# A change to a kernel

A Trainium2 kernel in Tile. Each change is traced through the code before it is run; then its result is given, and at the end why.

## The inputs

From the reference program:

~~~python
D_MODEL = 1024
BATCH = 1
SEQ = 1024
DEPTH = 2
DEC_BATCH = 8
DEC_SEQ = 16
PAST_LEN = 128
CHUNK = 64
N_A_LAYERS = DEPTH // 2
N_B_LAYERS = DEPTH - N_A_LAYERS
HG_EXPAND = 128
HG_HEADS = D_MODEL // HG_EXPAND
HG_K = HG_EXPAND
HG_V = D_MODEL // HG_HEADS
DA_HEADS = 8
DA_HEAD_DIM = D_MODEL // (2 * DA_HEADS)
DA_V_DIM = 2 * DA_HEAD_DIM
D_FF = 4 * D_MODEL
Q_BLOCK = 128
NORM_EPS = 1e-6
LAMBDA_STD = 0.1
kernel_name = 'yoco_hgrn2_diffattn_stream_step'
_drawn_inputs = setup_inputs
def setup_inputs(seed: int = 0) -> dict:
    key = jax.random.key(seed)
    ks = jax.random.split(key, 20)
    f32 = jnp.float32
    def w(k, shape, fan_in):
        return jax.random.normal(k, shape, f32) * (fan_in ** -0.5)
    def gain(k, shape):
        return 1.0 + 0.01 * jax.random.normal(k, shape, f32)
    return {
        'x_prompt': jax.random.normal(ks[0], (BATCH, SEQ, D_MODEL), f32),
        'x_sample': jax.random.normal(ks[1], (DEC_BATCH, DEC_SEQ, D_MODEL), f32),
        'cache_k': jax.random.normal(ks[2], (DEC_BATCH, PAST_LEN, DA_HEADS, 2, DA_HEAD_DIM), f32),
        'cache_v': jax.random.normal(ks[3], (DEC_BATCH, PAST_LEN, DA_HEADS, DA_V_DIM), f32),
        'state_hgrn': 0.5 * jax.random.normal(ks[4], (N_A_LAYERS, DEC_BATCH, HG_HEADS, HG_K, HG_V), f32),
        'norm_g': gain(ks[5], (DEPTH, 4, D_MODEL)),
        'w_hgrn_in': w(ks[6], (N_A_LAYERS, D_MODEL, 4 * D_MODEL), D_MODEL),
        'hgrn_lb_logits': 0.1 * jax.random.normal(ks[7], (N_A_LAYERS + 1, D_MODEL), f32),
        'hgrn_onorm_g': gain(ks[8], (N_A_LAYERS, D_MODEL)),
        'w_hgrn_out': w(ks[9], (N_A_LAYERS, D_MODEL, D_MODEL), D_MODEL),
        'kv_norm_g': gain(ks[10], (D_MODEL,)),
        'w_kv': w(ks[11], (D_MODEL, 2 * D_MODEL), D_MODEL),
        'w_dq': w(ks[12], (N_B_LAYERS, D_MODEL, D_MODEL), D_MODEL),
        'diff_lambda': LAMBDA_STD * jax.random.normal(ks[13], (N_B_LAYERS, 4, DA_HEAD_DIM), f32),
        'diff_subln_g': gain(ks[14], (N_B_LAYERS, DA_V_DIM)),
        'w_do': w(ks[15], (N_B_LAYERS, D_MODEL, D_MODEL), D_MODEL),
        'w_up': w(ks[16], (DEPTH, D_MODEL, D_FF), D_MODEL),
        'w_down': w(ks[17], (DEPTH, D_FF, D_MODEL), D_FF),
    }
def setup_inputs(seed=0):
    import zlib
    import numpy as np
    out = dict(_drawn_inputs(seed))
    spreads = {}
    factors = {'norm_g': 2.814,
     'hgrn_onorm_g': 7.478,
     'kv_norm_g': 5.824,
     'diff_lambda': 6.44,
     'diff_subln_g': 8.0}
    for name, (base, spread) in spreads.items():
        noise = np.random.default_rng([zlib.crc32(name.encode()), seed]).standard_normal(out[name].shape)
        drawn = base * np.exp(spread * noise) if base else spread * noise
        out[name] = __import__('jax').numpy.asarray(drawn.astype(out[name].dtype))
    for name, factor in factors.items():
        out[name] = (out[name] * factor).astype(out[name].dtype)
    return out
~~~

## The kernel

This version passes the check below. Parts that the changes do not touch are left out, as marked.

~~~python
import math
from contextlib import ExitStack
import concourse.bass as bass
import concourse.tile as tile
from concourse import mybir
from concourse.masks import make_identity
from concourse._compat import with_exitstack
F32 = mybir.dt.float32
F32R = mybir.dt.float32r
U8 = mybir.dt.uint8
BF16 = mybir.dt.bfloat16
AF = mybir.ActivationFunctionType
ALU = mybir.AluOpType
AX = mybir.AxisListType
PSUM = bass.MemoryType.PSUM
DRAM = bass.MemoryType.DRAM
P = 128
D = 1024
KT = D // P
NB = 9
NBP = 8
T = NB * P
TG = 384
NTG = T // TG
H = 8
# ... lines 26 to 28 left out
NP = NBP // 2
HT = NP * P
OPS = ("A11", "A12", "A22", "S1", "S2", "S3", "S4")
EPS = 1e-6
LEVELS = (1, 2, 4, 8, 16, 32, 64)
PIECES = ((0, 2, 1, 0, 1, 0), (1, 2, 1, 0, 2, 64), (2, 4, 2, 0, 2, 128), (4, 8, 4, 0, 4, 192),
          (8, 16, 8, 4, 8, 256), (8, 16, 8, 0, 4, 320), (16, 32, 16, 0, 16, 384))
BLOCKS = ((32, 512), (64, 576))
# ... lines 37 to 43 stand in the diff
FILL = (2, 0, 4, 0, 14)
AHEAD = 1
FIRST = (0, 1, 2, 3, 8, 4, 5, 6, 7)
# ... lines 47 to 52 left out
def view(ap, off, dims):
    return bass.AP(ap.tensor, ap.offset + off, [list(ap.ap[0])] + [list(d) for d in dims])
@with_exitstack
def tile_kernel(ctx, tc, x_prompt, x_sample, cache_k, cache_v, state_hgrn, norm_g, w_hgrn_in,
# ... lines 57 to 70 left out
    class Area:
        def __init__(self, stack, name, order="", **kw):
            self.stack, self.name, self.kw, self.pools, self.turns = stack, name, kw, {}, {}
            for tag in order.split():
                tag, _, n = tag.partition(":")
                if n:
                    self.turns[tag] = [0, int(n)]
                for i in range(int(n or 1)):
                    self.pool(tag + f"_{i}" * bool(n))
        def pool(self, tag):
            if tag not in self.pools:
                self.pools[tag] = self.stack.enter_context(
                    tc.tile_pool(name=f"{self.name}_{tag}", bufs=2, reuse_waits="tile", **self.kw))
            return self.pools[tag]
        def tile(self, shape, dtype, name, tag=None, **kw):
            tag = tag or name
            if tag in self.turns:
                i, n = self.turns[tag]
                self.turns[tag][0] = (i + 1) % n
                tag, kw = f"{tag}_{i}", dict(bufs=1)
            return self.pool(tag).tile(shape, dtype, tag=tag, name=name, **kw)
    cst = ctx.enter_context(tc.tile_pool(name="cst", bufs=1))
    glob = ctx.enter_context(tc.tile_pool(name="glob", bufs=1))
    dram = ctx.enter_context(tc.tile_pool(name="dram", bufs=1, space=DRAM))
# ... lines 95 to 101 stand in the diff
    def ps_aux(name):
        return ps[0].tile([P, 512], F32, tag="aux", name=name)
    def ps_wide(name):
        return ps[0].tile([P, 1024], F32, tag="wide", name=name)
    o_dr = [dram.tile([T, D], F32, tag=f"o{i}", name=f"o_dr{i}") for i in range(2)]
    h_dr = [dram.tile([T, D], F32, tag=f"h{i}", name=f"h_dr{i}") for i in range(3)]
    u_dr = [[dram.tile([NFP, P, HT], F32, tag=f"u{l}{c}", name=f"u_dr{l}{c}") for c in range(7)] for l in range(2)]
    us_dr = [[dram.tile([NFP, P, P], F32, tag=f"us{l}{c}", name=f"us_dr{l}{c}") for c in range(2)] for l in range(2)]
    t_dr = [[dram.tile([NFP, P, 512], F32, tag=f"td{l}{c}", name=f"t_dr{l}{c}") for c in range(2)] for l in range(2)]
    aTh = glob.tile([P, NB, KT, P], F32R, name="aTh")
    aTl = glob.tile([P, NB, KT, P], F32R, name="aTl")
    edge = ctx.enter_context(tc.tile_pool(name="edge", bufs=1, side="right"))
    edge.tile([P, 24], F32, name="edge")
    rings = [ExitStack()]
    wr = [Area(rings[0], "wr", "wst:2 whi:6 wlo:6", side="right")]
    def next_rings():
        rings[0].close()
        rings[0] = ExitStack()
        wr[0] = Area(rings[0], "wr", "wst:2 whi:6 wlo:6", side="right")
    pre = ctx.enter_context(ExitStack())
    prp = Area(pre, "pre", "mf raw tv mx e01 es  g0 jk ss rs_v rs_y rs_t "
               + " ".join(f"xb{b}" for b in reversed(range(NB))), side="right")
# ... lines 124 to 129 left out
    G_Q, G_KV, G_ON, G_SUB = 0, 8, 16, 24
    def load_w(src, a, n, gains=None, pool=None, sfx="", eng=None):
        pool = pool or wr[0]
        st = wr[0].tile([P, a, n], F32, tag="wst", name="wst", bufs=2)
# ... lines 134 to 139 left out
        lo = pool.tile([P, a, n], F32R, tag="wlo" + sfx, name="wlo", bufs=NW if not sfx else 1)
# ... lines 141 to 153 left out
        (eng or nc.vector).tensor_tensor(out=lo, in0=st, in1=hi.bitcast(F32), op=ALU.subtract)
        return hi, lo
    NW, NWO = 6, 5
    rsx = {}
    def rstd_of(ss, n, inv_d, pool, y=None):
        w = pool.tile([P, n], F32, tag="rs_v", name="rs_v", bufs=3)
        if y is None:
            y = pool.tile([P, n], F32, tag="rs_y", name="rs_y", bufs=3)
        t = pool.tile([P, n], F32, tag="rs_t", name="rs_t", bufs=3)
# ... lines 163 to 172 left out
    def sumsq(src, junk, pool):
        ss = pool.tile([P, 1], F32, tag="ss", name="ss", bufs=3)
        nc.scalar.activation(junk, src, AF.Square, accum_out=ss)
        return ss
    def bcast_gain(src, pool, bufs):
        g = pool.tile([P, D], F32, tag="gb", name="gb", bufs=bufs)
# ... lines 179 to 191 left out
    def half_T(src, hi, lo, tr=None, bank=None):
        tr = tr or (lambda o, i: nc.tensor.transpose(o, i, ident))
        pt = (bank or ps_aux)("pt").rearrange("p (k t) -> p k t", k=4)
        for k in range(4):
            tr(pt[:, k, :], src[:, k * P:(k + 1) * P])
        nc.scalar.copy(hi, pt)
        nc.vector.tensor_tensor(out=lo, in0=pt, in1=hi.bitcast(F32), op=ALU.subtract)
    def to_aT(a, b, psum=None, gain=None):
        for half in range(2):
# ... lines 201 to 215 left out
    def pre_norm(h, g2, junk, dst, pool, b):
        ss = sumsq(h, junk, pool)
# ... lines 218 to 240 left out
    def stats(blocks):
        ss = prp.tile([P, len(blocks)], F32, name="ss", bufs=4)
        for i, b in enumerate(blocks):
            jk = prp.tile([P, D], BF16, name="jk", bufs=1)
            nc.scalar.activation(jk, xb[b], AF.Square, accum_out=ss[:, i:i + 1])
        rs = rstd_of(ss, len(blocks), 1.0 / D, prp)
        for i, b in enumerate(blocks):
            rsx[b] = rs[:, i:i + 1]
    def norm_x(b):
        nc.vector.scalar_tensor_tensor(out=xb[b], in0=xb[b], scalar=rsx[b], in1=g0, op0=ALU.mult, op1=ALU.mult)
        to_aT(xb[b], b)
# ... lines 252 to 256 left out
    W0 = []
    g0 = prp.tile([P, D], F32, name="g0", bufs=1)
    for x in START.split():
        if x[0] == "x":
            load_x(int(x[1]))
        elif x[0] == "g":
# ... lines 263 to 268 stand in the diff
        elif x[0] == "r":
            r = 0
            for src in (hgrn_lb_logits[0:1], hgrn_lb_logits[1:2], norm_g[1:2, 0], kv_norm_g[None, :],
                        hgrn_onorm_g[0:1]):
                nc.sync.dma_start(out=raw[r:r + 8, :], in_=src.rearrange("o (a p) -> (o a) p", p=P))
                r += 8
            nc.sync.dma_start(out=raw[r:r + 1, :], in_=diff_subln_g)
        elif x[0] == "s":
# ... lines 277 to 280 left out
    for base, cm, st in ((0, 1, -16), (15, -1, 16)):
# ... lines 282 to 286 left out
    ssd = cst.tile([P, NBP, H], F32, name="ssd")
    rsd = cst.tile([P, NBP, H], F32, name="rsd")
# ... lines 289 to 292 left out
    gv = cst.tile([P, 33], F32, name="gv")
    mf = prp.tile([P, len(PIECES), 64], F32, name="mf", bufs=1)
    nc.gpsimd.memset(mf, 1.0)
    for li, (o, per, m, lo, hi, _) in enumerate(PIECES):
        v = mf[:, li, :].rearrange("p (j i) -> p j i", i=m)
        for base, cm, st in ((-lo, 1, -per), (hi - 1, -1, per)):
# ... lines 299 to 320 left out
    with ExitStack() as hs:
# ... lines 322 to 331 left out
        for h in range(H):
# ... lines 333 to 337 left out
            S = None
            for tg in range(NTG):
# ... lines 340 to 346 left out
                pf = ps_mm("pf")
# ... lines 348 to 361 left out
                V = hp.tile([P, 3, P], F32, name="V")
# ... lines 363 to 374 left out
                X = hp.tile([P, 3, 192], F32, name="X")
# ... lines 376 to 412 left out
                for c in range(3):
                    b = tg * 3 + c
                    cs = slice(c * P, (c + 1) * P)
                    smp = b == NBP
# ... lines 417 to 448 left out
                    else:
                        kt = hp.tile([P, P], F32, name="kt")
# ... lines 451 to 465 left out
                    if not smp:
# ... lines 467 to 475 left out
                        S = Sn
                        if b == NBP - 1:
                            nc.sync.dma_start(out=st_prompt[0, 0, h], in_=S)
                    else:
                        vh = hp.tile([P, P], F32R, name="vh", bufs=1)
                        vl = hp.tile([P, P], F32, tag="kt", name="vl")
                        nc.scalar.copy(vh, V[:, c, :])
                        nc.vector.tensor_tensor(out=vl, in0=V[:, c, :], in1=vh.bitcast(F32), op=ALU.subtract)
                        W1 = hp.tile([P, 2, 4, P], F32R, name="W1", bufs=1)
                        W2 = hp.tile([P, 4, P], F32R, name="W2", bufs=1)
# ... lines 486 to 497 left out
                        for q in range(2):
                            qr = slice(4 * q, 4 * q + 4)
                            own = slice(64 * q, 64 * q + 64)
                            nc.tensor.matmul(pw[:, qr, :], kst[:, q, :], W1[:, q], start=True, stop=False)
                            nc.tensor.matmul(pw[:, qr, :], kst[own, q, :], W2[own], start=False, stop=True)
                        nc.vector.tensor_tensor(out=Ss, in0=Ss, in1=pw, op=ALU.add)
                        nc.sync.dma_start(out=sto[h], in_=Ss)
    def out_weights(w, js, gains, pp):
        wv = w.rearrange("(k p) n -> p k n", p=P)
        W = {}
        for j in js:
            kr, nh = j % 4, j // 4
            W[kr, nh] = load_w(wv[:, 2 * kr:2 * kr + 2, nh * 512:(nh + 1) * 512], 2, 512, gains=gains and gains(kr),
                               eng=nc.gpsimd if gains is None else None, pool=pp if j >= NWO else None,
                               sfx=f"x{j}" if j >= NWO else "")
        return W
    def prepare(ob, b, o_src, osc, gain, pp, ts):
        nc.sync.dma_start(out=ob, in_=o_src[b * P:(b + 1) * P, :])
        rs = osc(ob, b, pp, ts)
        ov = ob.rearrange("p (h v) -> p h v", h=8)
        nc.vector.tensor_tensor(out=ov, in0=ov, in1=view(rs[:], 0, [(1, 8), (0, P)]), op=ALU.mult)
        to_aT(ob, b, ps_mm, gain)
    def out_half(o, W, nh, b):
        for k in range(KT):
            wt = W[k // 2, nh]
# ... lines 523 to 536 stand in the diff
                    prepare(block(b), b, o_src, osc, gain, pp, ts)
            order = LATE if early else range(NB)
            todo = [b for b in order if b not in early]
# ... lines 540 to 542 left out
            g1 = bcast_gain(g_post, pp, 2)
            g2 = bcast_gain(g_pre, pp, 2)
            done = set()
            for b in order:
                pm = ps_wide("pm")
                halves = [early[b]] if early.get(b) is not None else []
# ... lines 549 to 553 left out
                t = block(b) if b in early else blk[b]
                if early.get(b) is not None:
                    ss = ts.tile([P, 2], F32, name="ss", bufs=3)
                    for nh in range(2):
                        nc.scalar.activation(t[:, nh * 512:(nh + 1) * 512], halves[nh], AF.Square,
                                             accum_out=ss[:, nh:nh + 1])
                    nc.vector.tensor_tensor(out=ss[:, 0:1], in0=ss[:, 0:1], in1=ss[:, 1:2], op=ALU.add)
                    rs = rstd_of(ss[:, 0:1], 1, 1.0 / D, ts)
# ... lines 562 to 565 left out
                else:
                    rs = rstd_of(sumsq(pm, t, ts), 1, 1.0 / D, ts)
                    nc.vector.scalar_tensor_tensor(out=t, in0=pm, scalar=rs, in1=g1, op0=ALU.mult, op1=ALU.mult)
                hb = pp.tile([P, D], F32, tag="hb", name="hb", bufs=2)
                nc.sync.dma_start(out=hb, in_=h_old(b))
# ... lines 571 to 582 stand in the diff
        a11, a12, a21, a22 = e[:, 0:512], e[:, 512:D], o[:, 0:512], o[:, 512:D]
        tt = eng.tensor_tensor
        tt(out=a22, in0=a21, in1=a22, op=ALU.add)
        tt(out=a21, in0=a11, in1=a21, op=ALU.subtract)
        tt(out=a11, in0=a22, in1=a11, op=ALU.subtract)
        tt(out=a12, in0=a12, in1=a11, op=ALU.subtract)
        half_T(a11, aTh[:, j + NP, 0:4], aTl[:, j + NP, 0:4])
    def again(*a, **k):
        matmul(*a, skip_group_check=True, **k)
# ... lines 592 to 598 stand in the diff
            mk = {"A11": (0, 0), "A12": (0, 4), "S2": (NP, 0), "A22": (NP, 4)}
            def bank(tag):
                return B.tile([P, 512], F32, name=tag, bufs=1 if tag in "XU" else 3)
            def a_op(name, k):
                if name in mk:
                    o, k0 = mk[name]
                    return aTh[:, o:o + NP, k0 + k, :], aTl[:, o:o + NP, k0 + k, :]
                return SA[name][0][:, k, :], SA[name][1][:, k, :]
            def s_ops(name, src):
                n = name[1]
                SA[name] = h, lo = (R.tile([P, 4, HT], F32R, name=f"a{n}h", bufs=1),
                                    R.tile([P, 4, HT], F32R, name=f"a{n}l", bufs=1))
                for j in range(NP):
                    c = slice(j * P, (j + 1) * P)
                    half_T(src(j), h[:, :, c], lo[:, :, c], transpose, lambda n: bank("YZ"[j % 2]))
            def split(st, n, parts):
                a = L[0] if n % 3 == 2 else R
                h, lo = [a.tile([P, KT, 2 * P], F32R, name=f"s{n % 3}{x}", bufs=1) for x in "hl"]
                for r, c in parts:
                    nc.scalar.copy(h[:, r, c], st[:, r, c])
                    nc.vector.tensor_tensor(out=lo[:, r, c], in0=st[:, r, c], in1=h[:, r, c].bitcast(F32),
                                            op=ALU.subtract)
                return h, lo
            r0, r1, c0, c1, ca = slice(0, 4), slice(4, 8), slice(0, P), slice(P, 2 * P), slice(0, 2 * P)
            def load(i):
# ... lines 624 to 632 stand in the diff
                tt(out=b21, in0=b21, in1=b22, op=ALU.subtract)
            W = {"P1": ("A11", 0, 0, 0), "P2": ("A12", 0, 1, 0), "P3": ("S4", 0, 1, 1), "P4": ("A22", 1, 1, 0),
                 "P5": ("S1", 1, 0, 0), "P6": ("S2", 1, 1, 1), "P7": ("S3", 1, 0, 1)}
            def prod(out, name, sets, start):
                a, s, r, c = W[name]
                wh, wl = sets[s]
                cs = slice(c * P, (c + 1) * P)
                for k in range(4):
                    mm3(out, (wh[:, 4 * r + k, cs], wl[:, 4 * r + k, cs]), a_op(a, k), start and k == 0,
                        k == 3, matmul if start else again)
            add = nc.vector.tensor_tensor
            def relu2(c):
                nc.scalar.activation(c, c, AF.Relu)
# ... lines 646 to 648 left out
            def cell(tag="c"):
                if tag == "c0" or not L:
                    return R.tile([P, HT], F32, name="c0", bufs=1)
                return L[0].tile([P, HT], F32, name="c", bufs=7)
            def h_sums(i, c11, c12, c21, c22):
                s1, s2, s4 = cell(), cell(), cell("c0")
                add(out=s1, in0=c21, in1=c22, op=ALU.add)
                add(out=s2, in0=s1, in1=c11, op=ALU.subtract)
                add(out=c21, in0=c11, in1=c21, op=ALU.subtract)
                add(out=s4, in0=c12, in1=s2, op=ALU.subtract)
                for n, c in (("S1", s1), ("S2", s2), ("S3", c21), ("S4", s4)):
# ... lines 660 to 671 stand in the diff
                        prod(X, op, sets, True)
                        p1 = R.tile([P, HT], F32, name="p1", bufs=1)
                        nc.scalar.copy(p1, X)
# ... lines 675 to 693 stand in the diff
                        Y = bank("Y")
                        prod(Y, op, sets, True)
                        u2 = R.tile([P, HT], F32, name="u2", bufs=1)
                        add(out=u2, in0=Y, in1=p1, op=ALU.add)
                        if pend is not None:
                            h_sums(i - 1, **pend)
                    elif op == "P5":
                        Z = bank("Z")
# ... lines 702 to 716 stand in the diff
                        for k in range(KT):
                            mm3(U[:, 0:2 * P], aT_blk(k, NBP), (wh[:, k, :], wl[:, k, :]), k == 0, k == KT - 1, matmul)
                        hs = R.tile([P, 2 * P], F32, name="hs", bufs=1)
                        nc.scalar.activation(hs, U[:, 0:2 * P], AF.Relu)
                        nc.gpsimd.tensor_tensor(out=hs, in0=hs, in1=hs, op=ALU.mult)
                    elif op == "P3":
                        prod(Z, op, sets, False)
                        c = C["c12"] = cell()
                        add(out=c, in0=Z, in1=u2, op=ALU.add)
                        relu2(c)
                        store(c, "A12", i)
                        pt = U[:, 2 * P:4 * P]
                        for s in range(2):
                            transpose(pt[:, s * P:(s + 1) * P], hs[:, s * P:(s + 1) * P])
# ... lines 731 to 734 left out
                        if nx is not None:
                            tset = split(nx, 2 * i + 3, [(r1, ca), (r0, ca)])
                    elif op == "P4":
                        prod(Y, op, sets, False)
                        c = C["c21"] = cell()
                        add(out=c, in0=Y, in1=p1, op=ALU.add)
# ... lines 741 to 743 left out
    PASSES = (("P1", "A11", "B11", 0), ("P2", "A12", "B21", 1), ("P5", "S1", "T1", 0), ("P3", "S4", "B22", 1),
              ("P6", "S2", "T2", None), ("P7", "S3", "T3", None), ("P4", "A22", "T4", None))
    SUMS = {"T1": ("B11", "B12"), "T2": ("B22", "T1"), "T3": ("B22", "B12"), "T4": ("B21", "T2")}
    late, left = [], []
    def to_operand(b, y, bank):
        for c in range(2):
            half_T(y[:, c] if len(y.shape) > 2 else y[:, c * 512:(c + 1) * 512],
                   aTh[:, b, 4 * c:4 * c + 4], aTl[:, b, 4 * c:4 * c + 4], transpose, bank)
    rest = ExitStack()
    def mlp_down(l, g_post, h_old, h_new, last):
        wd = w_down[l].rearrange("(i s p) n -> s p i n", s=2, p=P)
# ... lines 755 to 761 stand in the diff
            ysm = R.tile([P, 2, 512], F32, name="ysm", bufs=1)
            gp = nc.gpsimd.tensor_tensor
            vt = nc.vector.tensor_tensor
            def s_bank(name):
                return B.tile([P, 512], F32, name="S", bufs=2)
            def split(h, lo, st):
                nc.scalar.copy(h, st)
                vt(out=lo, in0=st, in1=h.bitcast(F32), op=ALU.subtract)
            H_ITEMS = [(p, c) for p in range(7) for c in range(NC // 2 if p == 6 else NC)]
            H_ITEMS += [(7, j) for j in range(NP)]
            hraw, Hop, Sop = {}, {}, {}
            def h_load(n):
# ... lines 774 to 776 left out
                hraw[n] = st = L.tile([P, 2, HT] if p < 7 else [P, NFP // 2, P], F32, tag="hst", name="hst", bufs=3)
# ... lines 778 to 793 left out
                    st = R.tile([P, 2, P], F32, name="sst", bufs=2)
# ... lines 795 to 806 left out
                st = R.tile([P, 2, 512], F32, name="wst" + x, bufs=3 if x == "a" else 2)
# ... lines 808 to 819 left out
            def w_split(m):
# ... lines 821 to 829 left out
                Wop[p, c, n] = [R.tile([P, 2, 512], F32R, name=f"w{z}", bufs=4) for z in "hl"]
                split(*Wop[p, c, n], st)
            gain, step = [], [0]
            def finish(b, y):
                if not gain:
                    g = R.tile([P, 2, 512], F32, name="gb", bufs=1)
                    nc.sync.dma_start(out=g.rearrange("p a n -> p (a n)"), in_=g_post.broadcast_to([P, D]))
                    gain.append(g)
                hb = R.tile([P, 2, 512], F32, name="hb", bufs=2)
# ... lines 839 to 846 stand in the diff
                if last:
                    return
                jk = R.tile([P, 2, 512], BF16, name="jk", bufs=1)
                ss = sumsq(hb, jk, R)
                rs = rstd_of(ss, 1, 1.0 / D, R)
                if b >= NBP - 2 and b < NBP:
                    left.append((b, hf, rs))
# ... lines 854 to 859 stand in the diff
                elif p == "P2":
                    nc.scalar.copy(aE[:, 0, j], o)
                elif p == "P5":
                    nc.scalar.copy(aO[:, 1, j], o)
                elif p == "P3":
                    nc.scalar.copy(aE[:, 1, j], o)
                elif p == "P6":
                    vt(out=aO[:, 0, j], in0=aO[:, 0, j], in1=o, op=ALU.add)
                    vt(out=aE[:, 1, j], in0=aE[:, 1, j], in1=aO[:, 0, j], op=ALU.add)
                    gp(out=aO[:, 1, j], in0=aO[:, 1, j], in1=aO[:, 0, j], op=ALU.add)
                elif p == "P7":
                    vt(out=aO[:, 1, j], in0=aO[:, 1, j], in1=o, op=ALU.add)
                elif p == "P4":
                    vt(out=aO[:, 0, j], in0=aO[:, 0, j], in1=o, op=ALU.add)
# ... lines 874 to 882 left out
            for pi, (p, an, bn, sh) in enumerate(PASSES):
                new = p in ("P1", "P5", "P6", "P7")
                if new:
                    O = [B.tile([P, 512], F32, name="D", bufs=6) for _ in range(NP)]
                if p in ("P1", "P5"):
                    smp = s_bank("S")
                mm = matmul if new else again
                tail = p == "P4"
                for c in range(NC // 2 if tail else NC):
                    (ah, al), (bh, bl) = Hop[pi, c], Wop[pi, c, bn]
                    for j in range(NP):
                        js = slice(j * P, (j + 1) * P)
                        for q in range(2):
                            mm3(O[j], (ah[:, q, js], al[:, q, js]), (bh[:, q], bl[:, q]), new and c == 0 and q == 0,
                                c == NC - 1 and q == 1, mm)
                        if c == NC - 1:
                            evac(p, j, O[j])
                    if sh is not None:
                        (sh_, sl_), (wh, wl) = Sop[pi, c], Wop[pi, c, "B12" if p == "P5" else bn]
                        for q in range(2):
                            mm3(smp, (sh_[:, q], sl_[:, q]), (wh[:, q], wl[:, q]), new and c == 0 and q == 0,
# ... lines 904 to 907 left out
                    for _ in range(2 if p == "P5" else 1):
                        w_load(nw + 5)
                        w_split(nw + 4)
                        nw += 1
# ... lines 912 to 917 stand in the diff
                    nc.scalar.copy(ysm[:, p == "P3"], smp)
                if p == "P6":
                    todo = [(b, aE[:, :, b]) for b in range(NP)]
                if p == "P3":
                    todo = [(NBP, ysm)]
                if tail:
                    for j in range(NP):
                        ah, al = Hop[7, j]
                        for q in range(NC):
                            bh, bl = Wop[pi, NC // 2 + q // 2, bn]
# ... lines 928 to 934 stand in the diff
        banks[0].close()
        mlp_up(l, blk, keep)
        mlp_down(l, g_post, h_old, h_new, last)
        if last:
            rest.close()
    def next_stage(place):
        for i, (b, hf, rs) in enumerate(left):
            nc.scalar.activation(place[:, i], hf, AF.Copy, scale=rs)
            late.append((b, place[:, i]))
        rest.close()
        next_rings()
# ... lines 946 to 952 stand in the diff
        if b < NBP:
            b0 = b // PAIR * PAIR
            if b0 not in scaled:
                scaled.add(b0)
                rstd_of(ssd[:, b0:b0 + PAIR, :].rearrange("p b h -> p (b h)"), 8 * PAIR, 1.0 / P, ts,
                        rsd[:, b0:b0 + PAIR, :].rearrange("p b h -> p (b h)"))
            return rsd[:, b, :]
        jk = pp.tile([P, D], F32, tag="hb", name="jk", bufs=2)
        nc.vector.tensor_tensor(out=jk, in0=ob, in1=ob, op=ALU.mult)
        ss = ts.tile([P, 8], F32, tag="ss8", name="ss8")
# ... lines 963 to 971 stand in the diff
        cvv = cache_v.rearrange("b s h d -> h s b d")
        dl = ap.tile([P, 4, 64], F32, name="dl", bufs=1)
        nc.sync.dma_start(out=dl, in_=diff_lambda.rearrange("o a d -> o (a d)").broadcast_to([P, 256]))
# ... lines 975 to 979 left out
        nc.vector.tensor_reduce(out=dsum, in_=dp, axis=AX.X, op=ALU.add)
# ... lines 981 to 985 left out
        nc.vector.tensor_tensor(out=view(fold[:], 0, [(32, 4), (1, 16)]),
                                in0=view(ident[:], 0, [(32, 4), (1, 16)]),
                                in1=view(ident[:], 16, [(32, 4), (1, 16)]), op=ALU.add)
        bm = ap.tile([P, 2, 8], F32, name="bm", bufs=1)
        nc.gpsimd.memset(bm, 1.0)
        for base, cm, st in ((0, 1, -32), (31, -1, 32)):
# ... lines 992 to 995 left out
        for base, cm, st in ((-16, 1, -32), (31, -1, 32)):
# ... lines 997 to 1000 left out
        nc.vector.tensor_reduce(out=cv, in_=c4, axis=AX.X, op=ALU.add)
        nc.vector.tensor_scalar(nl1, nlam, -1.0, None, op0=ALU.add)
        nc.vector.tensor_scalar(cv, cv, nl1, 1.0, op0=ALU.mult, op1=ALU.add)
        Qx = ap.tile([P, 8, 2, 16], F32, name="Qx", bufs=1)
        nc.gpsimd.memset(Qx, 0.0)
# ... lines 1006 to 1016 stand in the diff
                yield
# ... lines 1018 to 1024 stand in the diff
            pj = ps_mm(name)
            for k in range(KT):
# ... lines 1027 to 1032 left out
        def keys(h, b, pj):
            V, KS, kts = KVb[h]
            hc = slice(h * P, (h + 1) * P)
            kt = ap.tile([P, P], F32, name="kt", bufs=5) if b < NBP else ap.tile([P, P], F32, name="k8")
            nc.scalar.copy(kt, pj[:, 0:P])
            nc.vector.tensor_copy(V[:, b, :], pj[:, P:2 * P])
            nc.sync.dma_start(out=rows(kp, ks, b)[:, hc], in_=kt)
            nc.sync.dma_start(out=rows(vp, vs, b)[:, hc], in_=V[:, b, :])
            kts[b] = kt
        def stack(h, b):
            V, KS, kts = KVb[h]
# ... lines 1044 to 1053 left out
        def queries(h, b, pj):
            q2 = ap.tile([P, 2 * P], F32, tag="q2", name="q2", bufs=9)
            nc.scalar.copy(q2, pj[:, :2 * P])
            Qb[h, b] = Qb[h + 1, b] = q2
        Wo, early = {}, {}
# ... lines 1059 to 1062 left out
        tail = wo_loads()
# ... lines 1064 to 1067 left out
                hold.append(ap.tile([P, 2, D], F32, name="KS0", bufs=1))
# ... lines 1069 to 1074 left out
        def stream():
            for h in range(H):
                V = ap.tile([P, NB, P], F32, name=f"V{h % 2}", bufs=1)
                KS = ap.tile([P, 2, NBP * P], F32R, name=f"KS{h % 2}", bufs=1)
# ... lines 1079 to 1104 left out
        def qc_step(h, i):
            qq = Qd[h, i] = ap.tile([P, 2, 2, 64], F32, name="qq", bufs=3)
            nc.gpsimd.tensor_copy(qq, view(Qb[h, i][:], (h % 2) * P, [(64, 2), (0, 2), (1, 64)]))
        def q_step(h, i):
            pq = PSM["pqT"]("pqT")
            qq = Qd[h, i]
# ... lines 1111 to 1120 left out
        def s_step(h, i, c):
            n = (i + 1) * P
            qd = Qd[h, i]
            KS = KVb[h][1]
# ... lines 1125 to 1177 left out
        def sl_step(h, f):
            pK = Sk[h, f] = ap.tile([P, 4, P], F32, name="pK", bufs=1)
            nc.sync.dma_start(out=pK, in_=ckv[h][:, 4 * f:4 * f + 4, :])
        def sk_step(h, f):
            pK = Sk.pop((h, f))
            pV = ap.tile([P, 4, P], F32, name="pV", bufs=1)
            nc.sync.dma_start(out=pV, in_=cvv[h][:, 4 * f:4 * f + 4, :])
            KT_s = ap.tile([P, 4, P + 16], F32, name="KT_s", bufs=1)
# ... lines 1186 to 1190 left out
        def sn_step(h, f):
            KT_s = Sk[h, f][0]
# ... lines 1193 to 1203 left out
        def ss_step(h, f):
            KT_s, pV = Sk.pop((h, f))
# ... lines 1206 to 1212 left out
            pf = ap.tile([P, P + 16], F32, name="pf")
# ... lines 1214 to 1216 left out
            px = ap.tile([P, 8, 16], F32, name="px", bufs=1)
# ... lines 1218 to 1220 left out
        def sf_step(h, f):
            pf, px, pV = Sp.pop((h, f))
# ... lines 1223 to 1225 left out
            ws = ap.tile([P, 2, P], F32, name="ws", bufs=1)
            nc.scalar.copy(ws, pw[:, :2 * P].rearrange("p (x t) -> p x t", x=2))
            Sw[h, f] = (ws, pV)
        def sv_step(h, f):
            ws, pV = Sw.pop((h, f))
# ... lines 1231 to 1235 left out
            so = ap.tile([P, P], F32, name="so", bufs=1)
# ... lines 1237 to 1241 left out
        S = dict(k=sk_step, n=sn_step, s=ss_step, f=sf_step, v=sv_step, l=sl_step)
# ... lines 1243 to 1249 left out
        seq = [(h, i) for h in range(H) for i in range(NBP)]
        def at(step, g, *a):
# ... lines 1252 to 1267 left out
        for g in range(len(seq)):
# ... lines 1269 to 1271 left out
            for op in ORDER.split():
# ... lines 1273 to 1277 left out
                elif o == "s":
                    at(s_step, g + 1, int(a))
                elif o == "a":
                    keys_of(g + 2 + AHEAD)
                    at(qc_step, g + 2 + AHEAD)
                elif o == "q":
                    at(q_step, g + 2)
                elif o == "t":
                    at(t_step, g)
                elif o == "v":
                    at(v_step, g)
# ... lines 1289 to 1291 left out
                elif o == "k":
                    keys_of(g + 3)
                elif o == "m":
                    for x in SAMPLE[i].split():
                        if x[0] == a:
                            hh, f = h + int(x[2]) // 2, int(x[2]) % 2
                            if hh < H:
                                need((hh, "b", NBP))
# ... lines 1300 to 1306 stand in the diff
         ((1, 1024, 8, 128), "float32"), ((1, 1, 8, 128, 128), "float32"), ((8, 16, 8, 2, 64), "float32"),
         ((8, 16, 8, 128), "float32"), ((1, 8, 8, 128, 128), "float32")]
def kernel(**inputs):
# ... lines 1310 to 1326 left out
~~~

## The check

Each version is built for the chip and then run in the instruction-level simulator with its race detector on. The run must end, and the outputs must be finite and agree with the reference within bounds. A version can fail by a data race, a semaphore race, a deadlock, NaN or inf, wrong values, a read of memory that it has not written, or a refusal by the build. The simulator fills memory that was never written with NaN and refuses most reads of bytes that still belong to an earlier tile. Tile gives a tile its slot at its first write; tiles of one tag take their slots in the order in which the code first writes them, while other ready work may be reordered; a deadlock over slots is found when the kernel is built.

## Change 1, to the kernel above

~~~diff
--- before.py
+++ after.py
@@ -37,7 +37,7 @@
 LAM_INIT = 0.8 - 0.6 * math.exp(-0.3 * 1)
 QK_SCALE = 64 ** -0.5
 NEG = -1e30
-START = 'x0 g x1 x2 n0 n1 n2 r W0 W1 x3 x4 x5 W2 W3 x6 x7 x8 s36 s69'
+START = 'x0 g x1 x2 n0 s13 m1 m2 r W0 W1 x3 x4 x5 W2 W3 x6 x7 x8 s36 s69'
 POOL_MLP = {1, 3, 5, 7, 8}
 POOL_OUT = {4}
 STEP, OWN, SOWN, UNIT = 8.3, 0.76, 0.82, 0.65
@@ -95,7 +95,7 @@
     banks, ps = [None], [None]
     def next_banks():
         banks[0] = ExitStack()
-        ps[0] = Area(banks[0], "ps", "mm:2 aux:2 wide:2", space=PSUM)
+        ps[0] = Area(banks[0], "ps", "mm aux wide", space=PSUM)
     next_banks()
     def ps_mm(name):
         return ps[0].tile([P, 512], F32, tag="mm", name=name)
@@ -263,6 +263,8 @@
             nc.sync.dma_start(out=g0, in_=norm_g[0:1, 0].broadcast_to([P, D]))
         elif x[0] == "n":
             stats([int(x[1])])
+            norm_x(int(x[1]))
+        elif x[0] == "m":
             norm_x(int(x[1]))
         elif x[0] == "W":
             W0.append(load_in(0, int(x[1])))
@@ -523,14 +525,13 @@
             mm3(o, aT_blk(k, b), (wt[0][:, k % 2, :], wt[1][:, k % 2, :]), k == 0, k == KT - 1)
     def out_proj(w, gains, gain, o_src, osc, g_post, h_old, h_new, g_pre, order, W=None, early={}):
         keep = ExitStack()
-        ts, blk = Area(keep, "ts", "ss ss8 rs_v rs_y rs_t t:8"), {}
+        ts, blk = Area(keep, "ts", "ss ss8 rs_v rs_y rs_t t:9"), {}
         with ExitStack() as os_:
             pp = Area(os_, "op", order)
             W = dict(W or {})
             W.update(out_weights(w, range(len(W), 8), gains, pp))
             def block(b):
-                blk[b] = (ts.tile([P, D], F32, name="t", bufs=NBP) if b < NBP
-                          else pp.tile([P, D], F32, name="t8", bufs=1))
+                blk[b] = ts.tile([P, D], F32, name="t")
                 return blk[b]
             def prep(b):
                 if b not in early:
@@ -571,12 +572,14 @@
                 (nc.gpsimd if b in POOL_OUT else nc.vector).tensor_tensor(out=hb, in0=hb, in1=t, op=ALU.add)
                 nc.sync.dma_start(out=h_new[b * P:(b + 1) * P, :], in_=hb)
                 pre_norm(hb, g2, t, t, ts, b)
-                if b < NP or b == NBP:
+                done.add(b)
+                if b == NBP:
+                    continue
+                if b < NP:
                     half_T(t[:, 0:512], aTh[:, b, 0:4], aTl[:, b, 0:4])
                 half_T(t[:, 512:D], aTh[:, b, 4:8], aTl[:, b, 4:8])
-                done.add(b)
                 if b < NBP and b ^ NP in done:
-                    pair_sums(blk, b % NP, nc.vector if len(done) == NBP else nc.gpsimd)
+                    pair_sums(blk, b % NP, nc.vector if len(done) > NBP - 3 else nc.gpsimd)
         return blk, keep
     def pair_sums(blk, j, eng):
         e, o = blk[j], blk[j + NP]
@@ -592,7 +595,7 @@
     def mlp_up(l, blk, keep):
         wu = w_up[l].rearrange("(k p) n -> p k n", p=P)
         with ExitStack() as ms, ExitStack() as ls:
-            R = Area(ms, "ur", "wst s0h s0l s1h s1l a4h a1h a1l a3h a3l a4l p1 u2 u3 c0 hs", side="right")
+            R = Area(ms, "ur", "wst s0h s0l s1h s1l a4h a1h a1l a3h a3l a4l p1 u2 c0 hs", side="right")
             B = Area(ms, "ub", "X U Y:3 Z:3", space=PSUM)
             L = []
             SA = {}
@@ -624,9 +627,9 @@
                 st = R.tile([P, KT, 2 * P], F32, name="wst", bufs=1)
                 nc.sync.dma_start(out=st, in_=wu[:, :, 2 * i * P:(2 * i + 2) * P])
                 return st
-            def sums(st):
+            def sums(st, eng):
                 b11, b12, b21, b22 = [st[:, 4 * r:4 * r + 4, c * P:(c + 1) * P] for r in range(2) for c in range(2)]
-                tt = nc.gpsimd.tensor_tensor
+                tt = eng.tensor_tensor
                 tt(out=b11, in0=b12, in1=b11, op=ALU.subtract)
                 tt(out=b12, in0=b22, in1=b12, op=ALU.subtract)
                 tt(out=b22, in0=b22, in1=b11, op=ALU.subtract)
@@ -660,12 +663,12 @@
                     store(c, n, i)
             st = load(0)
             raw = split(st, 0, [(r0, c0), (r0, c1), (r1, c0), (r1, c1)])
-            sums(st)
+            sums(st, nc.vector)
             tset = pend = nx = None
             for i in range(NFP):
                 sets = (raw, tset)
                 C = {}
-                seq = "P1 P2 T ops P6 P5 P7 smp P3 P4" if i == 0 else "P1 P6 P2 P5 P7 smp P3 P4"
+                seq = "P1 P2 T S1 P6 S3 P5 S4 P7 smp P3 P4" if i == 0 else "P1 P6 P2 P5 P7 smp P3 P4"
                 for op in seq.split():
                     if op == "P1":
                         X = bank("X")
@@ -675,19 +678,30 @@
                         if i > 0:
                             nx = load(i + 1) if i + 1 < NFP else None
                     elif op == "P2":
-                        prod(X, op, sets, False)
                         c = C["c11"] = cell()
-                        nc.scalar.activation(c, X, AF.Relu)
+                        if i == 0:
+                            V = bank("Z")
+                            prod(V, op, sets, True)
+                            add(out=c, in0=V, in1=p1, op=ALU.add)
+                            nc.scalar.activation(c, c, AF.Relu)
+                        else:
+                            prod(X, op, sets, False)
+                            nc.scalar.activation(c, X, AF.Relu)
                         nc.gpsimd.tensor_tensor(out=c, in0=c, in1=c, op=ALU.mult)
                         store(c, "A11", i)
                     elif op == "T":
                         tset = split(st, 1, [(r1, ca), (r0, ca)])
                         sets = (raw, tset)
                         nx = load(1)
-                    elif op == "ops":
-                        s_ops("S1", lambda j: blk[j + NP][:, 512:D])
-                        s_ops("S3", lambda j: blk[j + NP][:, 0:512])
-                        s_ops("S4", lambda j: blk[j][:, 512:D])
+                    elif op == "S1":
+                        s_ops(op, lambda j: blk[j + NP][:, 512:D])
+                    elif op == "S3":
+                        s_ops(op, lambda j: blk[j + NP][:, 0:512])
+                    elif op == "S4":
+                        s_ops(op, lambda j: blk[j][:, 512:D])
+                        for z in range(2):
+                            half_T(blk[NBP][:, z * 512:(z + 1) * 512], aTh[:, NBP, 4 * z:4 * z + 4],
+                                   aTl[:, NBP, 4 * z:4 * z + 4], transpose, lambda n: bank("YZ"[z]))
                         keep.close()
                         L.append(Area(ls, "ul", "s2h s2l c:7 hT"))
                     elif op == "P6":
@@ -702,15 +716,14 @@
                         prod(Z, op, sets, True)
                     elif op == "P7":
                         prod(Y, op, sets, False)
-                        u3 = R.tile([P, HT], F32, name="u3", bufs=1)
-                        add(out=u3, in0=Y, in1=p1, op=ALU.add)
                         c = C["c22"] = cell()
-                        add(out=c, in0=Z, in1=u3, op=ALU.add)
+                        add(out=c, in0=Y, in1=p1, op=ALU.add)
+                        add(out=c, in0=c, in1=Z, op=ALU.add)
                         relu2(c)
                         store(c, "A22", i)
                         if nx is not None:
                             raw = split(nx, 2 * i + 2, [(r0, ca), (r1, ca)])
-                            sums(nx)
+                            sums(nx, nc.gpsimd)
                     elif op == "smp":
                         U = bank("U")
                         wh, wl = sets[0]
@@ -755,7 +768,7 @@
         NC = NFP // 2
         with ExitStack() as ms:
             L = Area(ms, "dl", "hst:3 aO")
-            R = Area(rest, "dr", "wsta:3 aE gb wstb:2 sst:2 ysm jk wh:4 wl:4 hb:2 ss rs_v rs_y rs_t", side="right")
+            R = Area(rest, "dr", "wsta:3 aE gb wstb:2 sst:2 ysm jk wh:4 wl:4 hb:2 ss sh rs_v rs_y rs_t", side="right")
             B = Area(ms, "db", "D:6 S:2", space=PSUM)
             aO = L.tile([P, 2, NP, 512], F32, name="aO", bufs=1)
             aE = R.tile([P, 2, NP, 512], F32, name="aE", bufs=1)
@@ -839,8 +852,13 @@
                 hf = hb.rearrange("p a n -> p (a n)")
                 nc.sync.dma_start(out=hf, in_=h_old[b * P:(b + 1) * P, :])
                 jk = R.tile([P, 2, 512], BF16, name="jk", bufs=1)
-                ss = sumsq(y, jk, R)
-                (nc.gpsimd if b in POOL_MLP else nc.vector).tensor_tensor(out=y, in0=y, in1=gain[0], op=ALU.mult)
+                if b in half:
+                    ss = sumsq(y[:, 0], jk[:, 0], R)
+                    nc.vector.tensor_tensor(out=y[:, 0], in0=y[:, 0], in1=gain[0][:, 0], op=ALU.mult)
+                    nc.vector.tensor_tensor(out=ss, in0=ss, in1=half[b], op=ALU.add)
+                else:
+                    ss = sumsq(y, jk, R)
+                    (nc.gpsimd if b in POOL_MLP else nc.vector).tensor_tensor(out=y, in0=y, in1=gain[0], op=ALU.mult)
                 rs = rstd_of(ss, 1, 1.0 / D, R)
                 nc.vector.scalar_tensor_tensor(out=hb, in0=y, scalar=rs, in1=hb, op0=ALU.mult, op1=ALU.add)
                 nc.sync.dma_start(out=rows(yp, ys, b) if last else h_new[b * P:(b + 1) * P, :], in_=hf)
@@ -854,6 +872,12 @@
                     return
                 nc.scalar.activation(y, hb, AF.Copy, scale=rs)
                 late.append((b, y, step[0]))
+            half = {}
+            def second_half(b, y):
+                jk = R.tile([P, 2, 512], BF16, name="jk", bufs=1)
+                half[b] = R.tile([P, 1], F32, name="sh", bufs=NP)
+                nc.scalar.activation(jk[:, 0], y[:, 1], AF.Square, accum_out=half[b])
+                nc.gpsimd.tensor_tensor(out=y[:, 1], in0=y[:, 1], in1=gain[0][:, 1], op=ALU.mult)
             def evac(p, j, o):
                 if p == "P1":
                     nc.scalar.copy(aO[:, 0, j], o)
@@ -912,6 +936,8 @@
                     step[0] += 1
                     if late and late[0][2] < step[0] - 2:
                         to_operand(*late.pop(0)[:2], s_bank)
+                    if tail:
+                        second_half(NP + c, aO[:, :, c])
                     if todo and c % 3 == 1:
                         finish(*todo.pop(0))
                 if p in ("P2", "P3"):
@@ -928,7 +954,7 @@
                             mm3(O[j], (ah[:, q], al[:, q]), (bh[:, q % 2], bl[:, q % 2]), False, q == NC - 1, mm)
                         evac(p, j, O[j])
                         finish(NP + j, aO[:, :, j])
-                        while late and late[0][0] < NP + j - 1:
+                        while late and (late[0][0] < NP or j == NP - 1):
                             to_operand(*late.pop(0)[:2], s_bank)
     def mlp(l, blk, keep, g_post, h_old, h_new, last):
         rings[0].close()
@@ -946,7 +972,7 @@
         next_banks()
     blk, keep = out_proj(w_hgrn_out[0], lambda kr: [gv[:, G_ON + 2 * kr + i:G_ON + 2 * kr + i + 1] for i in range(2)],
              None, o_dr[0], lambda ob, b, pp, ts: rstd_of(ssh[:, b, :], 8, 1.0 / P, ts), norm_g[0:1, 1], lambda b: rows(xp, xs, b), h_dr[0],
-             norm_g[0:1, 2], "whix5 wlox5 whix6 wlox6 whix7 wlox7 gb:2 hb:2 t8")
+             norm_g[0:1, 2], "whix5 wlox5 whix6 wlox6 whix7 wlox7 gb:2 hb:2")
     mlp(0, blk, keep, norm_g[0:1, 3], h_dr[0], h_dr[1], False)
     scaled = set()
     def scale_heads(ob, b, pp, ts):
@@ -963,9 +989,8 @@
         nc.vector.tensor_reduce(out=ss, in_=jk.rearrange("p (h v) -> p h v", h=8), axis=AX.X, op=ALU.add)
         return rstd_of(ss, 8, 1.0 / P, ts)
     with ExitStack() as as_:
-        ap = Area(as_, "at", "kt q2 k8 KS0 V0 pK KT_s qq pf px ws so Qx KS1")
+        ap = Area(as_, "at", "q2 kt so KS0 V1 pf px ws KT_s V0 k8 Qx KS1")
         next_stage(ap.tile([P, 2, D], F32, name="KS1", bufs=1))
-        ap.pool("V1")
         wk = w_kv.rearrange("(k p) n -> p k n", p=P)
         wqv = w_dq[0].rearrange("(k p) n -> p k n", p=P)
         ckv = cache_k.rearrange("b s h c d -> h s b (c d)")
@@ -1006,11 +1031,13 @@
         PSM = {n: (ps_aux if n in AUX.split() else ps_mm) for n in ('pqT','kps','ptk','pn','pws','pos','scs')}
         KVb, Qb = {}, {}
         WT, ready = {}, set()
+        def per_row(g):
+            return [gv[:, g + i:g + i + 1] for i in range(4)]
         def loads(h):
             out = WT.setdefault(h, ([], []))
             for kh in range(2):
                 kr = slice(4 * kh, 4 * kh + 4)
-                gs = view(gv[:], G_KV + 4 * kh, [(1, 4), (0, 2 * P)])
+                gs = per_row(G_KV + 4 * kh) if h == 0 else view(gv[:], G_KV + 4 * kh, [(1, 4), (0, 2 * P)])
                 out[0].append(load_w([(lambda s: s[:, :, 0:P], wk[:, kr, h * P:(h + 1) * P]),
                                       (lambda s: s[:, :, P:2 * P], wk[:, kr, D + h * P:D + (h + 1) * P])],
                                      4, 2 * P, gains=gs))
@@ -1018,7 +1045,7 @@
             if h % 2 == 0:
                 for kh in range(2):
                     kr = slice(4 * kh, 4 * kh + 4)
-                    gs = view(gv[:], G_Q + 4 * kh, [(1, 4), (0, 2 * P)])
+                    gs = per_row(G_Q + 4 * kh) if h == 0 else view(gv[:], G_Q + 4 * kh, [(1, 4), (0, 2 * P)])
                     out[1].append(load_w(wqv[:, kr, h * P:(h + 2) * P], 4, 2 * P, gains=gs))
                     yield
         def project(w, b, name):
@@ -1300,7 +1327,7 @@
                                 S[x[1]](hh, f)
     blk, keep = out_proj(w_do[0], None, gv[:, G_SUB:G_SUB + 1], o_dr[1], scale_heads, norm_g[1:2, 1],
              lambda b: h_dr[1][b * P:(b + 1) * P, :], h_dr[2], norm_g[1:2, 2],
-             "whix5 wlox5 whix6 wlox6 whix7 wlox7 gb:2 hb:2 t8", Wo, early)
+             "whix5 wlox5 whix6 wlox6 whix7 wlox7 gb:2 hb:2", Wo, early)
     mlp(1, blk, keep, norm_g[1:2, 3], h_dr[2], None, True)
 _INS = ['x_prompt', 'x_sample', 'cache_k', 'cache_v', 'state_hgrn', 'norm_g', 'w_hgrn_in', 'hgrn_lb_logits', 'hgrn_onorm_g', 'w_hgrn_out', 'kv_norm_g', 'w_kv', 'w_dq', 'diff_lambda', 'diff_subln_g', 'w_do', 'w_up', 'w_down']
 _OUTS = [((1, 1024, 1024), "float32"), ((8, 16, 1024), "float32"), ((1, 1024, 8, 2, 64), "float32"),
~~~

### Trace

1. Hunks in order.
 - START: `n1 n2` becomes `s13 m1 m2`; touches `ss`, `rs_*`, `rsx`, `xb1`, `xb2`.
 - `next_banks`: PSUM tags `mm`, `aux`, `wide` become one pool of two buffers each.
 - `n` and new `m`: `m` calls `norm_x` only.
 - `out_proj`: `t:8` becomes `t:9`, and `t8` leaves `pp`.
 - `pre_norm` tail: block 8 is no longer transposed there; the engine choice of `pair_sums` moves.
 - `mlp_up`: `u3` dropped; `sums` takes an engine; the first trip's order is `P1 P2 T S1 P6 S3 P5 S4 P7 smp P3 P4`; P2 of trip 0 gets its own `Z` bank; block 8's transposes move into `S4`; P7 adds in place.
 - `mlp_down`: tag `sh`, `second_half`, `half`, and a new `late` condition.
 - Attention: pool order changes, `per_row` gains for h = 0; `t8` removed from the order strings.

2. START. `stats` writes one `rs` tile per call and `rsx[b] = rs[:, i:i + 1]`. Does a rotating `rs_y` of three buffers lose a value before use? The body of the `s` branch is left out; if it calls `stats` on a range, the tiles are n0, s13, s36, s69. The fourth takes the first's slot, and `norm_x(0)` has been written in code by then. The printed lines show no fault.

3. PSUM areas. `mm` is 1 bank times 2, `aux` 1 times 2, `wide` 2 times 2: 8 banks, as before. With one pool of two buffers a held tile leaves the other slot free for any successor, where strict turns would have insisted on the held one. Nothing is tightened except first-write order within a tag.

4. `t:9`. `block(b)` runs once per block, nine calls, turns 0 to 8, each its own pool with `bufs=1`. `blk[8]` now lives in `ts`, hence in `keep`, which closes only in `S4`. Is it alive when `S4` reads it? The reads precede `keep.close()`. Yes.

5. Block 8's operands. `aTh[:, NBP]` is now written in `S4` by `half_T(blk[NBP]...)`. The first reader in `mlp_up` is `aT_blk(k, NBP)` under `smp`, two entries later in the order. The other operands from `mk` use blocks 0 to 7. The data order is right.

6. Space at `mlp_up` before `keep.close()`. `aTh` and `aTl` take 2 * 36864 = 73728. `R`: `wst`, four `s`, six `a` tiles at 8192 give 90112; `p1`, `u2`, `c0` give 6144; `hs` 1024; together 97280. `ts` has 9 * 4096 = 36864. `edge` is 96. The sum is 207968 bytes of about 208 KiB (by the Trainium skill's SBUF page), leaving about 4,900 for `cst` and the small `ts` tiles. The printed `cst` tiles (`ssd`, `rsd` 256 each, `gv` 132) are small, but others are left out, so the total is close and cannot be completed.

7. P2 on trip 0. `V = bank("Z")` starts its own group, and `add(out=c, in0=V, in1=p1)` has one PSUM input and one SBUF input, which is legal on VectorE. `p1` was copied from `X` after P1, so c11 = P1 + P2. `cell()` gives `c0`, as `L` is empty. Closed.

8. P7. `c = Y + p1`, then `c + Z`: each instruction has one PSUM input. The sum equals the old one. Closed.

9. Operand availability in the new order. P6 takes `S2` from `mk`; P5 needs `SA["S1"]`, written in `S1`; P7 needs `S3`; P3 needs `S4`. All are written earlier in code. The names are right.

10. Bank turns of `mlp_up`. `B = Area(ms, "ub", "X U Y:3 Z:3")` makes single-buffer pools Y_0..Y_2 and Z_0..Z_2: `tile` does `i, n = self.turns[tag]`, advances by one, and sets `bufs=1`. Each `bank("Y")` therefore takes a fixed slot by count, whether another is free or not. `half_T` calls its bank once; `s_ops` uses `bank("YZ"[j % 2])` for j = 0..3, thus two Y and two Z. By hand for trip 0:
 - P2: Z_0.
 - S1: Y_0, Z_1, Y_1, Z_2.
 - P6: Y_2, kept in the name `Y`.
 - S3: Y_0, Z_0, Y_1, Z_1.
 - P5: Z_2, kept in the name `Z`.
 - S4, j = 0: Y_2.

11. Is P6's Y_2 finished when S4 wants it? P6 only starts that accumulation. `prod(Y, op, sets, False)` under P7 and again under P4 adds to it, and P4's `add(out=c, in0=Y, in1=p1...)` reads it. So the tile in Y_2 is live until P4, after S4 in the code. The new tile of tag Y_2 cannot receive its first write until then, as that pool has one buffer.

12. Could P7, P3 and P4 run ahead of S4 to free it? P3 multiplies `SA["S4"]`, whose `a4h`/`a4l` blocks come from S4's `half_T`, which reads the tile waiting for Y_2. P3, in turn, precedes P4 on TensorE. More directly, the S4 transpose itself stands before P7 and P4 in the TensorE stream; even if the scheduler lifted them, they could not escape completely. P7 writes c22 through `cell()`, which in code comes from `L`, an area opened after `keep.close()`; `keep` holds the `blk` tiles that S4 reads. P7's c tile thus sits in space released only after S4's reads.

13. Z shows the same. S4 continues j = 1: Z_0, j = 2: Y_0, j = 3: Z_1, then block 8's halves: Y_1, then Z_2. Z_2 is P5's tile, live until P3's `add(out=c, in0=Z, in1=u2...)`. P3 needs `a4`, and its matmuls stand behind that very half in the TensorE stream. A second cycle, independent of the first.

14. Check of the count against the old order. There all twelve transposes ran in `ops` before P6: six Y and six Z, so P6 got Y_0 and P5 Z_0 with nothing live. Later trips take one Y and one Z each, and the earlier one is done after P4. The counting model agrees with a passing kernel; the interleaving makes the difference.

15. `mlp_down`. NC = NFP // 2; NFP follows from w_up's 4096 columns in pieces of 256, thus 16 and NC = 8, so the tail's c runs 0..3 and `second_half(NP + c, aO[:, :, c])` covers blocks 4 to 7. `aO[:, 1]` gets its last addition in P7, before P4. `gain` is filled by an earlier `finish`. `half` holds four `sh` tiles; `sh` without a turn count takes `bufs=NP`. The halves of the sum add up. No fault seen.

16. Attention. Tags absent from the order string, such as `qq` and `pK`, are made by `pool()` on first use. `per_row` gives four [P, 1] gains; the `load_w` branch for lists is left out, while `out_weights` already passes such lists. No finding.

17. Weighing. The space in step 6 is tight but unproved. The slot cycles in steps 11 to 13 hold on every schedule and arise in the first `mlp_up`: the S4 transpose waits for Y_2, whose holder ends at P4, and P4 comes after P3, which needs that transpose. The forecast is a deadlock over slots, found when the kernel is built.

Verdict before the run: it deadlocks (chance of passing: 4 in 100).

### Result

The version deadlocked.

~~~text
DeadlockException: Deadlock detected!
Tile wst_9268 (needed by I-9269, InstDMACopy from kernel.py::628) is waiting for a slot of tag 'wst' (without tag= or offset=, a tile's tag is its name) of pool 'ur_wst' (bufs=1); all of that tag's slots are held by wst_8974.
Tile Y_9066 (needed by I-9067, InstMatmult from kernel.py::189) is waiting for a slot of tag 'Y_2' of pool 'ub_Y_2' (bufs=1); all of that tag's slots are held by Y_9006.
If the tiles on a line above must be live at the same time, raise bufs= for their tag or give some of them another tag.
  line 1350, in kernel: with tile.TileContext(nc, schedule_with_timeline_sim=True) as tc:
~~~

## Trying a fix

Steps 10 to 13 found it: `Y_9066`, S4's first transpose bank, wants `Y_2`, held by `Y_9006`, P6's open sum. The `wst` line follows from it: the next piece waits for `wst_8974`, whose splits come after P7. Transposes need any free bank, not a fixed turn.

~~~diff
--- before.py
+++ after.py
@@ -597,5 +597,5 @@
         with ExitStack() as ms, ExitStack() as ls:
             R = Area(ms, "ur", "wst s0h s0l s1h s1l a4h a1h a1l a3h a3l a4l p1 u2 c0 hs", side="right")
-            B = Area(ms, "ub", "X U Y:3 Z:3", space=PSUM)
+            B = Area(ms, "ub", "X U Y Z", space=PSUM)
             L = []
             SA = {}
~~~

`bank` already passes `bufs=3` for Y and Z, so each becomes one pool of three slots and the total stays 8 banks. While P6 holds one Y and P5 one Z, S4's three tiles of each tag share the other two slots, freed by each `half_T`. P7 and P4 still add to P6's bank. The remaining risks are the 2048 bytes more of SBUF before `keep.close()` and the left-out `load_w` branch for four gains, both not reached as faults so far. Chance of passing: 85 in 100.

The patched version passed the check.

The run confirms that three shared slots each for Y and Z let S4's transposes pass the tiles that P6 and P5 hold, and that neither the extra 2048 bytes nor the `load_w` branch fails the check; the patched version was not run on a chip. The patch cures the fault. It gives up the fixed turns of Y and Z and no part of the change. The other place to mend is the calls `bank("YZ"[j % 2])` and `bank("YZ"[z])`, where transposes could draw banks apart from the products' turns.

## Why change 1 failed

The rule is the kernel's own turn code: `Area.tile` picks the next single-buffer pool by count, whether another is free or not. A tile that lands on a held slot waits for the holder's last use, and no schedule helps when that use depends on the waiting tile. Before the change, all of the first trip's transposes that draw Y or Z banks came before P6, so no Y or Z accumulator was open while they drew them.

On a chip. The build stops while the instructions are being ordered, so no program exists and nothing reaches a chip.

The trace in hindsight. The forecast was right. Steps 10 and 11 decided it with the hand count and the holder's later use, and step 12 gives the dependence that keeps the holder live. Step 13's second landing, on Z_2, follows from the same count. That it closes a cycle independent of the first rests on the TensorE order: the `a4` blocks that P3 needs do not wait for block 8's half, but P3's matmuls stand behind that half in the TensorE stream. The message does not show it, and the patched version removes both landings. Step 14's count of six Y and six Z before P6 holds. Step 3 had already named the contrast that the patch uses: in one pool of several buffers, a held tile leaves the other slots to its successors. Steps 2, 6 and 16 rested on left-out lines (the `s` branch, the rest of `cst`, the list branch of `load_w`). The patched version leaves the START string, `t:9` and `per_row` as they are, which settles those doubts for the check.

To carry over. When short-lived tiles that share rotating single-buffer tags with accumulators are moved between an accumulator's first and last use, count the turns by hand. A successor landing on the held slot deadlocks if the holder's last use depends on it.
